# A change to a kernel

A Trainium2 kernel in raw Bass. Each change is traced through the code before it is run; then its result is given, and at the end why.

## The inputs

From the reference program:

~~~python
D_MODEL = 1024
BATCH = 1
SEQ = 256
DEPTH = 1
HEAD_DIM = 64
RMS_EPS = 1e-6
NEG_INF = -1e30
ATTN_SCALE = HEAD_DIM ** -0.5
POOL_WIDTH = 512
POOL_GROUPS = 4
POOL_GROUP_DIM = POOL_WIDTH // POOL_GROUPS
POOL_WINDOWS = (2, 4, 8, 16)
SWA_Q_HEADS = 8
SWA_KV_HEADS = 2
SWA_GROUP = SWA_Q_HEADS // SWA_KV_HEADS
SWA_WINDOW = 128
SWA_BLOCK = 128
SWA_WIDTH = SWA_Q_HEADS * HEAD_DIM
SWA_KV_WIDTH = SWA_KV_HEADS * HEAD_DIM
MOBA_HEADS = 8
MOBA_BLOCK = 256
MOBA_TOPK = 3
MOBA_Q_CHUNK = 64
MOBA_WIDTH = MOBA_HEADS * HEAD_DIM
N_BRANCH = 3
IN_SIZES = (POOL_WIDTH, POOL_WIDTH,
            SWA_WIDTH, SWA_KV_WIDTH, SWA_KV_WIDTH, SWA_WIDTH,
            MOBA_WIDTH, MOBA_WIDTH, MOBA_WIDTH, MOBA_WIDTH,
            N_BRANCH * D_MODEL)
IN_WIDTH = sum(IN_SIZES)
N_FOX_HEADS = 8
N_SB_HEADS = 8
FOX_WIDTH = N_FOX_HEADS * HEAD_DIM
SB_WIDTH = N_SB_HEADS * HEAD_DIM
N_GROUPS = 4
EXPERTS_PER_GROUP = 4
N_EXPERTS = N_GROUPS * EXPERTS_PER_GROUP
TOP_K_EXPERTS = 2
N_MOD = 6
def setup_inputs(seed=0):
    out = dict(first_inputs(seed))
    for name, value in second_inputs(seed + 1).items():
        if name != "x":
            out[name + "_2"] = value
    return out
def setup_inputs(seed=0):
    import zlib
    import numpy as np
    out = dict(_drawn_inputs(seed))
    spreads = {}
    factors = {'sink_logits': 8.0,
     'ada_b_2': 3.33,
     'norm1_g_2': 8.0,
     'b_forget_2': 8.0,
     'norm2_g_2': 5.529,
     'router_group_b_2': 8.0,
     'router_expert_b_2': 8.0,
     'final_g_2': 2.802}
    for name, (base, spread) in spreads.items():
        noise = np.random.default_rng([zlib.crc32(name.encode()), seed]).standard_normal(out[name].shape)
        drawn = base * np.exp(spread * noise) if base else spread * noise
        out[name] = jnp.asarray(drawn.astype(out[name].dtype))
    for name, factor in factors.items():
        out[name] = (out[name] * factor).astype(out[name].dtype)
    return out
~~~

## The kernel

This version passes the check below. Parts that the changes do not touch are left out, as marked.

~~~python
from contextlib import ExitStack
import numpy as np
import concourse.bass as bass
from concourse import mybir
F32 = mybir.dt.float32
F32R = mybir.dt.float32r
I32 = mybir.dt.int32
ALU = mybir.AluOpType
ACT = mybir.ActivationFunctionType
X = mybir.AxisListType.X
LN_EXP, SILU_SET = "natural_log_exp_and_others", "silu_and_others"
P = 128
T = 256
TT = T // P
D = 1024
KD = D // P
HD = 64
W512 = 512
EPS = 1e-6
NEG = -1e30
N_MOD = 6
N_EXPERTS = 16
# ... lines 23 to 25 left out
SLOTS = 64
PAIRS = N_EXPERTS // 2
WINDOWS = (2, 4, 8, 16)
CHUNK = KD * W512
RING = 5
DOUBLED = 4
SPLIT = 4
POOL_FROM = 4
FIRST = ("cv",)
# ... lines 35 to 41 left out
VEC = {}
# ... lines 43 to 48 left out
CON = {}
# ... lines 50 to 72 left out
def plan():
    steps = []
# ... lines 75 to 91 left out
    ada = list(range(2 * N_MOD))
# ... lines 93 to 114 left out
    for name in ("cz", "bz", "az", "ax", "cq", "ck"):
        unit("fm", name, 0)
        if name == "ck":
            unit("mix", 0)
        unit("fm", name, 1)
        if name in ("ax", "ck"):
# ... lines 121 to 127 stand in the diff
    low_due = None
    for n, (u, entering) in enumerate(seq):
        unit_and_heads(u, entering)
# ... lines 131 to 153 left out
    one, two, va, vb = ("wout", 1, 0), ("wout", 1, 1), ("va",), ("vb",)
    def merge_and_out(br, blk):
        first = blk == 1
# ... lines 157 to 220 left out
    for u, n in seq:
# ... lines 222 to 226 left out
        if u == ("tm", "h3", 0):
            steps.append(("y_split_low", "f"))
        if u == ("proj", "f", 0, 1):
            steps.append(("y_split", "s"))
# ... lines 231 to 237 stand in the diff
    steps.append(("scale_router",))
# ... lines 239 to 245 stand in the diff
    unit("logit", 0)
    steps.append(("residual", 0))
    unit("xT", 1, 1)
    unit("pick", 0)
    steps.append(("residual", 1))
    unit("logit", 1)
    steps.append(("scale", 3, 1))
# ... lines 253 to 261 stand in the diff
    split = []
    for s in [s for s in steps if s[0] != "split"]:
        split += [c for c in chunk_of(s) if c[0] != "ada" and c not in split]
    places, before = [], {}
# ... lines 266 to 276 left out
    for m, (place, first_use) in enumerate(places):
        if split[m] in PLACED:
            continue
        for i, q in enumerate(PIECES):
            at = min([place + i * (first_use - place) // (2 * SPLIT)] + [p for p, _ in places[m + 1:m + 2]])
# ... lines 282 to 285 left out
    steps = [x for i, s in enumerate(steps) for x in before.get(i, []) + [s]]
# ... lines 287 to 312 left out
STEPS, CHUNKS = plan()
UNITS = [s[1:] for s in STEPS if s[0] == "unit"]
SILU = ("cz", "bz", "az")
# ... lines 316 to 322 left out
def last_reader(chunk, first=False):
# ... lines 324 to 326 left out
    free, uses, slots, loads = [0] * RING, [0] * RING, [], []
# ... lines 328 to 333 left out
    return slots, loads, uses, sorted((at, s) for s, at in enumerate(free))
SLOTS_OF_CHUNKS, LOADS_OF_SLOT, DENSE_LOADS, SLOTS_LEFT = place_chunks()
# ... lines 336 to 342 left out
SILU_UNITS = [u for u in UNITS if u[0] == "fm" and u[1] in SILU]
SIGMOIDS = [s for s in STEPS if s[0] == "sigmoid"]
NORMS = [s[1:] for s in STEPS if s[0] == "norm"] + [(4, 0), (4, 1)]
HALF_NORMS = [s[1:] for s in STEPS if s[0] == "norm_half"]
XN_NORMS = [s for s in NORMS if s[0] in (0, 2, 3)]
def two_block_kernel(nc, a, out):
# ... lines 349 to 353 left out
    with ExitStack() as ctx:
        def sb(name, shape, dt=F32):
            return ctx.enter_context(nc.sbuf_tensor(name, shape, dt))
        def sem(name):
            return ctx.enter_context(nc.semaphore(name))
# ... lines 359 to 368 left out
        hT, work, mixed, gates, fa_w, fa_hi, x_res, sig, fox_pick = (two_names(n, shape) for n, shape in shared.items())
        as_rounded = lambda ap: bass.AP(rounded[ap.tensor.name], ap.offset, ap.ap)
        was_rounded = lambda ap: as_rounded(ap).bitcast(F32)
# ... lines 372 to 378 left out
        stat = sb("stat", [P, 10, 9])
        hstat = sb("hstat", [P, 2, 12])
        mod = sb("mod", [P, 2 * N_MOD, 4])
        aff = sb("aff", [P, 2, KD])
# ... lines 383 to 394 left out
        xn = gate_tm[:, 0]
        fin_g = sig[:, :, :].rearrange("p h n -> p (h n)")
        fox = sig[0:8, :, :].rearrange("p h n -> p (h n)").rearrange("p (r t) -> p r t", r=4)
        fox_split = sig[0:104, :, :].rearrange("p h n -> p (h n)")[:, 0:384]
        tmp = attn[:, :, :].rearrange("p b n -> p (b n)")[:, D:D + W512]
# ... lines 400 to 407 left out
        pool_x, pool_a, pool_b = (gates[:, n:n + 4, :] for n in (12, 16, 20))
        tm2 = lambda at: work[:, at:at + 1024].rearrange("p (t n) -> p t n", t=TT)
        qm, km, vm, qs = fm4(0), fm4(1024), tm2(2048), fm4(3072)
# ... lines 411 to 432 stand in the diff
            return unit_bank[n % 3] if n < n_late else bank[4 + (n - n_late) % 4]
        cs = lambda name: con[:, CON[name]]
        ident, ones = cs("ident"), cs("ones")
# ... lines 436 to 441 left out
        fin1_loaded = sem("fin1_loaded")
        fin2_loaded = sem("fin2_loaded")
# ... lines 444 to 470 left out
        xn_ready = sem("xn_ready")
        pooled_ready = sem("pooled_ready")
        scores_done = sem("scores_done")
        scores_masked = sem("scores_masked")
# ... lines 475 to 488 left out
        rstd_ready = sem("rstd_ready")
# ... lines 490 to 492 left out
        rounds_ready = sem("rounds_ready")
        dve_chain = sem("dve_chain")
        act_chain = sem("act_chain")
# ... lines 496 to 503 stand in the diff
        combine_ready = sem("combine_ready")
        actT_done = sem("actT_done")
        combT_done = sem("combT_done")
        actT_evicted = sem("actT_evicted")
        slotT_ready = sem("slotT_ready")
        y_high_ready = sem("y_high_ready")
        down_done = sem("down_done")
        gated_ready = sem("gated_ready")
        gated_left = sem("gated_left")
# ... lines 513 to 519 stand in the diff
        def evicted(u):
            return (act_evicted if evictor(u) == "act" else dve_evicted), evict_count(u)
# ... lines 522 to 568 left out
        def _(sp):
# ... lines 570 to 645 left out
            sp.wait_ge(unit_done, UNITS.index(("mix", 1)) + 1)
            load_early(EARLY_PARTS[1:])
            load(0, 0, 0, 1, True)
            sp.wait_ge(scores_masked, 32)
# ... lines 650 to 653 left out
            sp.wait_ge(rounds_ready, 1)
            rounds = sp.value_load(n_rounds[0:1, 0:1], min_val=1, max_val=T // SLOTS)
            with sp.If(rounds > 1):
                with sp.Fori(1, rounds) as r:
# ... lines 658 to 663 stand in the diff
                    sp.wait_ge(out_ready, 2 * t + half + 1)
                    sp.dma_start(out[0][t * P:(t + 1) * P, cols], x_res[:, t, cols]).then_inc(stored, 16)
            sp.wait_ge(stored, 16 * 2 * TT)
        @block.tensor
        def _(pe):
# ... lines 669 to 681 left out
            def wait_piece(n, c, q):
                if last_reader(c, first=True) == n + 1:
                    if low_on_dve(c, q):
                        pe.wait_ge(chunk_split, DVE_LOWS.index((c, q)) + 1)
                    else:
                        pe.wait_ge(chunk_split_pool, POOL_LOWS.index((c, q)) + 1)
# ... lines 688 to 884 left out
            def values(p):
                if p % 4 == 0:
                    pe.wait_ge(*evicted((("tm", "cv", 1), ("bkv",), ("tm", "va", 1), ("tm", "vb", 1))[p // 4]))
# ... lines 888 to 890 left out
                pair = [(h % 2, o_bank[HD * (h % 2):HD * (h % 2) + HD, :], operands(h)[2]) for h in (2 * p, 2 * p + 1)]
                for at, o, v in pair:
                    nc.tensor.matmul(o[:, 0:T], v[0], probT[:, at, 0:T], start=True, stop=False,
                                     skip_group_check=True)
                for at, o, v in pair:
                    last = nc.tensor.matmul(o[:, P:T], v[1], probT[:, at, T:T + P], start=False, stop=True,
                                            skip_group_check=True)
                last.then_inc(o_done, 1)
            def residual(n):
                t, half = n // 2, n % 2
                return nc.tensor.matmul(out_bank[n], ident, x_res[:, t, half * W512:(half + 1) * W512], start=True, stop=True,
                                        skip_group_check=True)
# ... lines 903 to 909 left out
            for s in STEPS:
                if s[0] == "residual":
                    if s[1] == 0:
# ... lines 913 to 921 stand in the diff
                elif s[0] == "unit":
                    unit(n, s[1:], (1,) if begun else (0, 1))
# ... lines 924 to 930 left out
            def scatter(odd, t, half):
                cols = slice(half * W512, (half + 1) * W512)
                for y in (y_high_pair, y_pair):
                    last = nc.tensor.matmul(out_bank[2 * t + half], as_rounded(slotT[odd][:, t * P:(t + 1) * P]),
                                            as_rounded(y[:, cols]), start=False, stop=True, skip_group_check=True)
# ... lines 936 to 963 stand in the diff
                def gate_up(e):
# ... lines 965 to 983 stand in the diff
                for t in range(TT):
                    for half in range(2):
                        last = scatter(1 - odd, t, half)
                last.then_inc(scatter_done, 1)
                pe.wait_ge(act_ready, it * 2 + 1)
                pe.wait_ge(act_ready, it * 2 + 2)
# ... lines 990 to 1000 stand in the diff
                            last = nc.tensor.matmul(gu_bank[e][HD * half:HD * half + HD, :],
                                                    actT[:, k, e * SLOTS:(e + 1) * SLOTS],
                                                    pair_rows(4 + e, odd, k)[:, half * W512:(half + 1) * W512],
                                                    start=k == 0, stop=k == 3, skip_group_check=True)
                    last.then_inc(down_done, 1)
# ... lines 1006 to 1009 left out
            pe.wait_ge(y_ready, rounds * (2 * PAIRS) + 1)
            for t in range(TT):
                scatter(1, t, 0)
            pe.wait_ge(y_ready, rounds * (2 * PAIRS) + 2)
# ... lines 1014 to 1016 left out
        def _(act_e):
            links = [0]
            def link(ins):
                links[0] += 1
                ins.then_inc(act_chain, 1)
                act_e.wait_ge(act_chain, links[0])
# ... lines 1023 to 1142 left out
            def sigmoid(first_tile):
# ... lines 1144 to 1152 left out
            def split(c, q):
# ... lines 1154 to 1158 left out
                if c == ROAMING:
                    if q == 0:
                        act_e.wait_ge(unit_done, last_reader(("proj", "b")))
                    elif q == 2:
                        act_e.wait_ge(*evicted(("proj", "a", 1, 1)))
                elif SPLITS.index(c) >= 2 and q == PIECES[0]:
                    act_e.wait_ge(unit_done, last_reader(SPLITS[SPLITS.index(c) - 2]))
                nc.scalar.activation(as_rounded(high_piece(c, q)), src[:, piece_of(c, q)], ACT.Copy).then_inc(chunk_hi, 1)
            def y_split(br):
                if br == "a":
# ... lines 1169 to 1185 stand in the diff
                nc.scalar.activation(as_rounded(fa_hi[:, :, :]), fa_w[:, :, :], ACT.Copy).then_inc(fa_hi_ready, 1)
            def logf():
                act_e.wait_ge(act_evicted, evict_count(("fa",)))
                link(nc.scalar.activation(fox[:, 1, :], fox[:, 0, :], ACT.Abs))
                link(nc.scalar.activation(fox[:, 2, :], fox[:, 1, :], ACT.Exp, scale=-1.0))
                nc.scalar.activation(fox[:, 1, :], fox[:, 2, :], ACT.Ln, bias=1.0).then_inc(fox_log, 1)
            n = 0
            for s in STEPS:
# ... lines 1194 to 1205 left out
                elif s[0] == "T":
                    turned(2 * s[1])
                    turned(2 * s[1] + 1)
                elif s[0] == "logf":
                    logf()
# ... lines 1211 to 1246 stand in the diff
        def _(pool_e):
            for s in STEPS:
                if s[0] == "split" and not low_on_dve(*s[1:]):
                    _, c, q = s
                    pool_e.wait_ge(chunk_hi, HIGHS.index((c, q)) + 1)
# ... lines 1252 to 1255 left out
        def _(dve):
            v = nc.vector
            links = [0]
            def link(ins):
                links[0] += 1
                ins.then_inc(dve_chain, 1)
                dve.wait_ge(dve_chain, links[0])
# ... lines 1263 to 1267 left out
            v.tensor_tensor(c_wide[:, :, 0], c_tmp[:, 0, :], vec[:, VEC["c"]], ALU.mult).then_inc(c_ready, 1)
            def picks():
# ... lines 1270 to 1274 left out
            def norm_half(n, t):
                s = stat[:, NORMS.index((n, t)), :]
                dve.wait_ge(half_sumsq_ready, HALF_NORMS.index((n, t)) + 1)
                v.tensor_scalar(s[:, 8:9], s[:, 6:7], 1.0 / D, EPS, ALU.mult, ALU.add).then_inc(half_mean_ready, 1)
# ... lines 1279 to 1281 left out
            def scale(n, t):
# ... lines 1283 to 1286 left out
                if (n, t) in HALF_NORMS:
                    dve.wait_ge(half_mean_ready, HALF_NORMS.index((n, t)) + 1)
                    eps = s[:, 8:9]
                v.tensor_scalar(s[:, 1:2], s[:, 0:1], 1.0 / D, eps, ALU.mult, ALU.add).then_inc(ms_ready, 1)
# ... lines 1291 to 1296 left out
                if n == 3:
                    last.then_inc(rstd_ready, 1)
                    return
                link(last)
                rstd = s[:, 7:8]
# ... lines 1302 to 1310 stand in the diff
                        dve.wait_ge(norm_rows_ready, 1)
                        v.scalar_tensor_tensor(xn[:, t, :], x_res[:, t, :], rstd, norm_rows, ALU.mult, ALU.mult)\
                         .then_inc(xn_ready, 1)
# ... lines 1314 to 1316 left out
                    v.tensor_scalar(xn[:, t, :], x_res[:, t, :], rstd, None, ALU.mult).then_inc(xn_ready, 1)
            def unit(n, u):
# ... lines 1319 to 1323 left out
                if kind == "fm":
# ... lines 1325 to 1327 left out
                    v.tensor_tensor(flat(z), b, sig[:, i % 2, :], ALU.mult).then_inc(dve_evicted, 1)
                    return
                dve.wait_ge(unit_done, n + 1)
                if u in HI_UNITS:
                    dve.wait_ge(hi_ready, HI_UNITS.index(u) + 1)
                if kind == "hT" and u[1] == 0:
                    _, _, t, half = u
                    rows, cols = slice(4 * half, 4 * half + 4), slice(t * P, (t + 1) * P)
# ... lines 1336 to 1371 left out
                elif kind == "proj":
# ... lines 1373 to 1377 left out
                    if br not in "cf":
                        link(last)
                        dst, one, two = dict(b="bbc", a="aab", s="ffs")[br]
# ... lines 1381 to 1394 left out
                elif kind == "logit":
                    dve.wait_ge(*evicted(("wout", 2, 1, 1)))
                    last = v.tensor_copy(logit_parts[u[1]], b[:, 0:P])
                elif kind == "pick":
# ... lines 1399 to 1401 left out
                    rstd = stat[:, NORMS.index((3, t)), 7:8]
                    dve.wait_ge(rstd_ready, t + 1)
                    dve.wait_ge(*evicted(("rbias",)))
# ... lines 1405 to 1416 stand in the diff
                dve.wait_ge(*evicted(("fm", "ax", 1)))
                src = pool_x
                for i, w in enumerate(WINDOWS):
# ... lines 1420 to 1431 left out
            def split_low(c, q):
                dve.wait_ge(chunk_hi, HIGHS.index((c, q)) + 1)
# ... lines 1434 to 1436 left out
            def y_split_low(br):
                dve.wait_ge(y_hi, Y_SPLITS.index(br) + 1)
                v.tensor_tensor(as_rounded(y_low[br]), y_low[br], was_rounded(y_high[br]), ALU.subtract).then_inc(y_split_done, 1)
# ... lines 1440 to 1442 left out
            def mods(i):
# ... lines 1444 to 1509 left out
            def logf():
# ... lines 1511 to 1523 left out
                v.tensor_copy(as_rounded(fox_split[HD + 32:HD + 40]), was_rounded(low_at)).then_inc(fox_split_done, 1)
            def ranks(dst, logits, n, scratch):
# ... lines 1526 to 1534 left out
                link(v.tensor_reduce(dst, more, X, ALU.add))
            def scale_router():
                dve.wait_ge(o_done, 16)
# ... lines 1538 to 1543 stand in the diff
                link(v.memset(slotT[1], 0.0))
                v.tensor_copy(as_rounded(slotT[1]), slotT[1]).then_inc(slotT_ready, 1)
            def route():
                dve.wait_ge(*evicted(("pick", 1)))
# ... lines 1548 to 1554 stand in the diff
                 .then_inc(group_shifted, 1)
                rank = rt[:, 150:190].rearrange("p (n e) -> p n e", e=4)
                ranks(rank, logits, fours, 400)
                erank = rank[:, TT:fours]
                top = rt[:, 200:208]
                two = rt[:, 210:242].rearrange("p (n e) -> p n e", e=4)
                v.tensor_scalar(top, rt[:, 150:158], 0.5, None, ALU.is_lt)
# ... lines 1562 to 1567 stand in the diff
                link(v.tensor_tensor(ed, ed, two, ALU.mult))
                link(v.tensor_reduce(esum, ed, X, ALU.add))
                v.reciprocal(gsum, gsum)
                link(v.reciprocal(f, esum))
# ... lines 1572 to 1597 stand in the diff
                    unit(n, s[1:])
# ... lines 1599 to 1618 stand in the diff
                for e in range(2):
# ... lines 1620 to 1645 stand in the diff
                    left = v.tensor_tensor(y_pair[rows, 0:W512], gu_bank[e][0:HD, :], gate_rows[0:HD, 1, 0:W512], ALU.mult)
                    if e == 1:
# ... lines 1648 to 1653 stand in the diff
                    v.tensor_tensor(as_rounded(y_pair[:, cols]), y_pair[:, cols], was_rounded(y_high_pair[:, cols]), ALU.subtract)\
                     .then_inc(y_ready, 1)
# ... lines 1656 to 1663 stand in the diff
                norm(4, t)
def by_partition(w):
    return np.ascontiguousarray(w.reshape(-1, P, w.shape[1]).transpose(1, 0, 2).reshape(P, -1))
def chunk_weights(inp, c):
    if c[0] == "ada":
        w, at = inp["ada_w_2"], c[1] * W512
# ... lines 1670 to 1673 left out
    elif c[0] == "wout":
        w, at = inp[("w_out", "w_out_2")[c[1] - 1]], c[2] * W512
# ... lines 1676 to 1680 left out
    elif c[0] in IN1 or c[0] in IN2:
        w, at = (inp["w_in"], IN1[c[0]]) if c[0] in IN1 else (inp["w_in_2"], IN2[c[0]])
    else:
        w, at = ((inp["w_in"], IN1["gate"]) if c[0][0] == "g" else (inp["w_in_2"], IN2["gate"]))
        at += W512 * int(c[0][1])
    return w[0][:, at:at + W512]
def kernel(**inputs):
# ... lines 1688 to 1690 left out
    columns = lambda v: v.reshape(-1, P).T
# ... lines 1692 to 1719 left out
~~~

## The check

Each version is built for the chip and then run in the instruction-level simulator with its race detector on. The run must end, and the outputs must be finite and agree with the reference within bounds. A version can fail by a data race, a semaphore race, a deadlock, NaN or inf, wrong values, a read of memory that it has not written, or a refusal by the build. The simulator fills memory that was never written with NaN and refuses most reads of bytes that still belong to an earlier tile. The race detector takes semaphore waits and drains, with what follows from them, as order. Queue order serves between TensorE's matmuls and transposes, except in the row-tile case below; on another engine it does not order a compute instruction's write after an earlier compute instruction's read, whatever the distance. It also counts as data races, when nothing orders them, two engines on one PSUM bank and 32-partition quadrant, reads included; two matmuls from different row tiles of one tiling mode into one bank and quadrant; and two Pool instructions in which different Q7 cores both read or both write the same 16 partitions, the cores being counted from each operand's start partition. A wait on an engine's compute instruction covers its earlier compute instructions. Most reads of SBUF or PSUM bytes last written under another tensor's name are refused, padding included.

## Change 1, to the kernel above

~~~diff
--- before.py
+++ after.py
@@ -121,7 +121,7 @@
             some_ada()
         if name == "ax":
             steps += [("picks",), ("pool",)]
-    steps.append(("load_final_g", 0))
+    steps.append(("load_final_g",))
     todo = pairs_of_heads(0)
     seq = [(("fm", "bq", 0), 1), (("fm", "bq", 1), 1), (("bkv",), 1)]
     seq += [(("tm", f"g{i}", t), 2 if (i, t) in ((2, 0), (3, 0), (0, 0)) else 1) for i in (4, 5, 2, 3, 0, 1) for t in range(TT)]
@@ -231,7 +231,7 @@
         if u == ("proj", "f", 1, 0):
             steps.append(("y_split_low", "s"))
     assert not todo
-    steps += [("sigmoid", 8), ("mods", 1), ("load_final_g", 1)]
+    steps += [("sigmoid", 8), ("mods", 1)]
     merge_and_out("s", 2)
     steps += [("norm", 3, 0), ("scale", 3, 0)]
     unit("rbias")
@@ -239,7 +239,7 @@
     unit("wout", 2, 1, 0)
     unit("xT", 0, 0)
     unit("xT", 0, 1)
-    steps += [("norm_half", 3, 1), ("xn", 3, 0), ("zero",)]
+    steps += [("norm_half", 3, 1), ("xn", 3, 0), ("zero",), ("xn_lo", 0)]
     unit("wout", 2, 1, 1)
     steps.append(("norm", 3, 1))
     unit("xT", 1, 0)
@@ -253,9 +253,9 @@
     unit("pick", 1)
     steps += [("xn", 3, 1), ("residual", 2)]
     some_ada()
-    steps.append(("route",))
+    steps += [("route",), ("xn_lo", 1)]
     unit("rank")
-    steps.append(("slots",))
+    steps += [("slots",), ("weigh",)]
     some_ada(mod_only=True)
     steps.append(("residual", 3))
     assert not ada and not ada_due
@@ -411,22 +411,26 @@
         kb2, vb2 = gates[:, 16:20, :], gates[:, 20:24, :].rearrange("p k t -> p (k t)").rearrange("p (t n) -> p t n", t=TT)
         kvs = work[:, 4096:4608]
         soft = mixed[:, 2, 0:3, :].rearrange("p k t -> p (k t)").rearrange("p (b n) -> p b n", b=2)
-        xg = work[:, 0:1024].rearrange("p (k s) -> p k s", k=KD)
-        onehot = work[:, 1024:1280].rearrange("p (t e s) -> p t e s", t=TT, e=2)
-        combine = work[:, 1280:1536].rearrange("p (t e s) -> p t e s", t=TT, e=2)
-        act = work[:, 1536:2048]
-        sil = work[:, 2048:3072].rearrange("p (e f) -> p e f", e=2)
-        actT = work[:, 3072:3584].rearrange("p (k s) -> p k s", k=4)
-        y_pair = work[:, 3584:4608]
+        xg = work[:, 0:2048].rearrange("p (k s) -> p k s", k=KD)
+        onehot = work[:, 2048:2560].rearrange("p (t e s) -> p t e s", t=TT, e=4)
+        act = work[:, 2560:3072]
+        sil = [work[HD:P, 3072:3584], tmp[HD:P, :]]
+        actT = work[:, 3584:4096].rearrange("p (k s) -> p k s", k=4)
+        y_pair = work[:, 4096:5120]
         y_high_pair = x_res[:, 1, :]
-        slotT = [work[:, at:at + T] for at in (4608, 5964)]
-        weight = work[:, 6220:6222]
-        rt = work[:, 4864:5964]
+        slotT = [work[:, at:at + T] for at in (5120, 6136)]
+        rt = work[:, 5376:6136]
+        combine = rt[:, 400:656].rearrange("p (t e s) -> p t e s", t=TT, e=2)
+        weight = work[:, 6392:6394]
+        xn_high = xn
+        xn_low = [fin_g, x_res[:, 0, :]]
+        fin2_g = gates[:, 8:12, :].rearrange("p k t -> p (k t)")
         psum = ctx.enter_context(nc.psum_tensor("psum", [P, 8, W512], F32))
         bank = [psum[:, i, :] for i in range(8)]
         unit_bank, o_bank, score_bank, trans_bank = bank[0:3], bank[3], bank[4:6], bank[6:8]
         out_bank = bank[0:4]
         gu_bank, x_bank = bank[4:6], bank[6:8]
+        FIRST_BANKS = (bank[4], bank[7], bank[5], bank[7])
         norm_rows = psum[:, 4:6, :].rearrange("p h n -> p (h n)")
         n_late = UNITS.index(("wout", 2, 1, 0))
         def unit_bank_of(n):
@@ -496,8 +500,7 @@
         onehot_ready = sem("onehot_ready")
         pos_moved = sem("pos_moved")
         gather_done = sem("gather_done")
-        xg_act = sem("xg_act")
-        xg_dve = sem("xg_dve")
+        xg_ready = [sem(f"xg_ready{q}") for q in range(4)]
         gu_done = sem("gu_done")
         silu_done = sem("silu_done")
         act_ready = sem("act_ready")
@@ -513,7 +516,8 @@
         y_ready = sem("y_ready")
         scatter_done = sem("scatter_done")
         tile_done = sem("tile_done")
-        residuals_done = sem("residuals_done")
+        residual_done = sem("residual_done")
+        xn_lo_ready = sem("xn_lo_ready")
         out_ready = sem("out_ready")
         stored = sem("stored")
         block = ctx.enter_context(nc.Block())
@@ -658,6 +662,8 @@
                     load_some(r * PAIRS, 0, 0, gates_0 + gates_1 + downs)
                     load_some(r * PAIRS + 1, 1, 1, gates_0 + gates_1)
                     load_rest_of_round(r)
+            sp.wait_ge(gu_done, rounds * (2 * PAIRS))
+            sp.dma_start(fin2_g, a["fin2"]).then_inc(fin2_loaded, 16)
             for t in range(TT):
                 for half in range(2):
                     cols = slice(half * W512, (half + 1) * W512)
@@ -913,9 +919,7 @@
                         for m in range(n_late - 3, n_late):
                             pe.wait_ge(*evicted(UNITS[m]))
                     pe.wait_ge(*evicted(("wout", 2, s[1] // 2, 1)))
-                    last = residual(s[1])
-                    if s[1] == 3:
-                        last.then_inc(residuals_done, 1)
+                    residual(s[1]).then_inc(residual_done, 1)
                 if s[0] == "begin":
                     unit(n, s[1:], (0,))
                     begun = True
@@ -936,28 +940,35 @@
                 return last
             def turn_slots(it):
                 pe.wait_ge(combine_ready, it + 1)
-                pe.wait_ge(xg_act, it + 1)
                 for t in range(TT):
                     last = nc.tensor.transpose(x_bank[0][:, t * P:(t + 1) * P],
                                                combine[:, t].rearrange("p e s -> p (e s)"), ident)
                 last.then_inc(combT_done, 1)
-            def gather(it, half, turned=None):
-                pe.wait_ge(onehot_ready, it + 1)
-                if half == 0 and turned is not None:
-                    pe.wait_ge(slotT_ready, turned + 2)
-                for k in range(4):
+            def gather_part(b, q, low):
+                for k in (2 * q, 2 * q + 1):
                     for t in range(TT):
-                        f = (4 * half + k) * P
-                        last = nc.tensor.matmul(x_bank[half][:, k * P:(k + 1) * P], xn[:, t, f:f + P],
-                                                onehot[:, t].rearrange("p e s -> p (e s)"),
-                                                start=t == 0, stop=t == TT - 1)
-                last.then_inc(gather_done, 1)
+                        x = xn_low[t] if low else xn_high[:, t, :]
+                        last = nc.tensor.matmul(b[:, k % 2 * T:(k % 2 + 1) * T], as_rounded(x[:, k * P:(k + 1) * P]),
+                                                as_rounded(onehot[:, t].rearrange("p e s -> p (e s)")),
+                                                start=not low and t == 0, stop=low and t == TT - 1, skip_group_check=True)
+                return last
+            def gather(b, q):
+                gather_part(b, q, False)
+                gather_part(b, q, True).then_inc(gather_done, 1)
             pe.wait_ge(*evicted(("rank",)))
+            pe.wait_ge(*evicted(("ada", 2 * N_MOD - 1)))
+            pe.wait_ge(onehot_ready, 1)
             pe.wait_ge(xn_ready, len(XN_NORMS))
-            gather(0, 0)
-            gather(0, 1)
+            gather_part(FIRST_BANKS[0], 0, False)
+            gather_part(FIRST_BANKS[1], 1, False)
+            pe.wait_ge(xn_lo_ready, TT)
+            gather_part(FIRST_BANKS[0], 0, True).then_inc(gather_done, 1)
+            gather_part(FIRST_BANKS[1], 1, True).then_inc(gather_done, 1)
+            pe.wait_ge(*evicted(("mod", 2 * N_MOD - 1)))
+            gather(FIRST_BANKS[2], 2)
+            pe.wait_ge(xg_ready[1], 1)
+            gather(FIRST_BANKS[3], 3)
             turn_slots(0)
-            pe.wait_ge(*evicted(("mod", 2 * N_MOD - 1)))
             pe.wait_ge(rounds_ready, 1)
             rounds = pe.value_load(n_rounds[0:1, 0:1], min_val=1, max_val=T // SLOTS)
             def expert_pair(it, before, odd):
@@ -965,19 +976,18 @@
                     pair_loaded(pe, 2 * e, it, before, odd)
                     pair_loaded(pe, 2 * e + 1, it, before, odd)
                     for k in range(KD):
-                        if (e, k) == (0, 0):
-                            pe.wait_ge(xg_act, it + 1)
-                        if (e, k) == (0, 4):
-                            pe.wait_ge(xg_dve, it + 1)
+                        if e == 0 and k % 2 == 0:
+                            pe.wait_ge(xg_ready[k // 2], before + 1)
                         for half in range(2):
                             last = nc.tensor.matmul(gu_bank[e][HD * half:HD * half + HD, :],
-                                                    xg[:, k, e * SLOTS:(e + 1) * SLOTS],
+                                                    xg[:, k, (2 * odd + e) * SLOTS:(2 * odd + e + 1) * SLOTS],
                                                     pair_rows(2 * e + half, odd, k),
                                                     start=k == 0, stop=k == KD - 1, skip_group_check=True)
                     last.then_inc(gu_done, 1)
                 pe.wait_ge(gated_ready, it * 2 + 1)
                 gate_up(0)
-                gather(it + 1, 0, it)
+                pe.wait_ge(slotT_ready, it + 2)
+                turn_slots(it + 1)
                 pe.wait_ge(gated_ready, it * 2 + 2)
                 gate_up(1)
                 pe.wait_ge(y_ready, it * 2 + 2)
@@ -990,11 +1000,18 @@
                 for k in range(4):
                     last = nc.tensor.transpose(gu_bank[1][:, k * P:(k + 1) * P], act[:, k * P:(k + 1) * P], ident)
                 last.then_inc(actT_done, 1)
-                gather(it + 1, 1)
+                if odd:
+                    pe.wait_ge(onehot_ready, before + 2)
+                    gather(x_bank[1], 0)
+                    pe.wait_ge(slotT_ready, it + 3)
+                    gather(x_bank[0], 1)
                 pe.wait_ge(actT_evicted, it + 1)
                 for e in range(2):
-                    if e == 1:
-                        turn_slots(it + 1)
+                    if odd and e == 1:
+                        pe.wait_ge(xg_ready[0], before + 2)
+                        gather(x_bank[1], 2)
+                        pe.wait_ge(xg_ready[1], before + 2)
+                        gather(x_bank[0], 3)
                     pair_loaded(pe, 4 + e, it, before, odd)
                     for k in range(4):
                         for half in range(2):
@@ -1169,17 +1186,12 @@
                     act_e.wait_ge(*evicted(("mix", 1)))
                 act_e.wait_ge(o_evicted, dict(a=4, c=4, b=8, f=12, s=16)[br])
                 nc.scalar.activation(as_rounded(y_high[br]), y_low[br], ACT.Copy).then_inc(y_hi, 1)
-            def load_final_g(i):
-                if i == 0:
-                    act_e.wait_ge(*evicted(SILU_UNITS[-1]))
-                    act_e.dma_start(fin_g, a["fin1"]).then_inc(fin1_loaded, 16)
-                else:
-                    act_e.wait_ge(scores_done, 12)
-                    act_e.wait_ge(scores_masked, 24)
-                    act_e.dma_start(fin_g, a["fin2"]).then_inc(fin2_loaded, 16)
+            def load_final_g():
+                act_e.wait_ge(*evicted(SILU_UNITS[-1]))
+                act_e.dma_start(fin_g, a["fin1"]).then_inc(fin1_loaded, 16)
             def xn_scaled(n, t):
                 act_e.wait_ge(rstd_ready, t + 1)
-                nc.scalar.activation(xn[:, t, :], x_res[:, t, :], ACT.Identity,
+                nc.scalar.activation(as_rounded(xn_high[:, t, :]), x_res[:, t, :], ACT.Identity,
                                      scale=stat[:, NORMS.index((n, t)), 7:8]).then_inc(xn_ready, 1)
             def fa_split():
                 act_e.wait_ge(small_loaded, 16 * 3)
@@ -1211,36 +1223,41 @@
                 elif s[0] == "route":
                     act_e.wait_ge(group_shifted, 1)
                     nc.scalar.activation(rt[:, 100:140], rt[:, 100:140], ACT.Exp).then_inc(group_exp, 1)
-            def xg_half(it):
-                act_e.wait_ge(gather_done, it * 2 + 1)
-                for k in range(4):
-                    last = nc.scalar.activation(xg[:, k, :], x_bank[0][:, k * P:(k + 1) * P], ACT.Identity,
-                                                scale=aff[:, 1, k:k + 1],
-                                                bias=mod[:, 6:8, :].rearrange("p c j -> p (c j)")[:, k:k + 1])
-                last.then_inc(xg_act, 1)
-            xg_half(0)
+            def xg_phase(group, q, b):
+                act_e.wait_ge(gather_done, group * 4 + q + 1)
+                for k in (2 * q, 2 * q + 1):
+                    last = nc.scalar.activation(xg[:, k, :], b[:, k % 2 * T:(k % 2 + 1) * T], ACT.Identity,
+                                                scale=aff[:, 1, k:k + 1], bias=mod[:, 6 + k // 4, k % 4:k % 4 + 1])
+                last.then_inc(xg_ready[q], 1)
+            for q in range(3):
+                xg_phase(0, q, FIRST_BANKS[q])
             nc.scalar.preload_act_table_set(SILU_SET)
             act_e.wait_ge(rounds_ready, 1)
             rounds = act_e.value_load(n_rounds[0:1, 0:1], min_val=1, max_val=T // SLOTS)
             with act_e.Fori(0, rounds) as r:
-                with act_e.Fori(0, PAIRS) as pair:
-                    it = r * PAIRS + pair
-                    for e in range(2):
-                        act_e.wait_ge(gu_done, it * 2 + e + 1)
-                        nc.scalar.activation(sil[HD:P, e, :], gu_bank[e][0:HD, :], ACT.Silu).then_inc(silu_done, 1)
-                    act_e.wait_ge(actT_done, it + 1)
-                    nc.scalar.activation(actT.rearrange("p k s -> p (k s)"), gu_bank[1], ACT.Copy)\
-                      .then_inc(actT_evicted, 1)
-                    xg_half(it + 1)
-                    act_e.wait_ge(scatter_done, it + 1)
-                    for half in range(2):
-                        cols = slice(half * W512, (half + 1) * W512)
-                        if half == 0:
-                            act_e.wait_ge(gated_ready, it * 2 + 3)
-                            act_e.wait_ge(gated_left, it + 1)
-                        else:
-                            act_e.wait_ge(gated_ready, it * 2 + 4)
-                        nc.scalar.activation(as_rounded(y_high_pair[:, cols]), y_pair[:, cols], ACT.Copy).then_inc(y_high_ready, 1)
+                with act_e.Fori(0, PAIRS // 2) as two_pairs:
+                    for odd in range(2):
+                        it = r * PAIRS + two_pairs * 2 + odd
+                        group = r * (PAIRS // 2) + two_pairs + 1
+                        for e in range(2):
+                            act_e.wait_ge(gu_done, it * 2 + e + 1)
+                            nc.scalar.activation(sil[e], gu_bank[e][0:HD, :], ACT.Silu).then_inc(silu_done, 1)
+                        act_e.wait_ge(actT_done, it + 1)
+                        nc.scalar.activation(actT.rearrange("p k s -> p (k s)"), gu_bank[1], ACT.Copy)\
+                          .then_inc(actT_evicted, 1)
+                        if odd:
+                            xg_phase(group, 0, x_bank[1])
+                            xg_phase(group, 2, x_bank[1])
+                        act_e.wait_ge(scatter_done, it + 1)
+                        for half in range(2):
+                            cols = slice(half * W512, (half + 1) * W512)
+                            if half == 0:
+                                act_e.wait_ge(gated_ready, it * 2 + 3)
+                                act_e.wait_ge(gated_left, it + 1)
+                            else:
+                                act_e.wait_ge(gated_ready, it * 2 + 4)
+                            nc.scalar.activation(as_rounded(y_high_pair[:, cols]), y_pair[:, cols], ACT.Copy)\
+                              .then_inc(y_high_ready, 1)
             for t in range(TT):
                 norm(4, t)
         @block.gpsimd
@@ -1302,9 +1319,10 @@
                 if n in (1, 4):
                     dve.wait_ge(fin1_loaded if n == 1 else fin2_loaded, 16)
                     x = x_res[:, t, :] if n == 1 else psum[:, 2 * t:2 * t + 2, :].rearrange("p h n -> p (h n)")
+                    g = fin_g if n == 1 else fin2_g
                     for half in range(2):
                         cols = slice(half * W512, (half + 1) * W512)
-                        v.scalar_tensor_tensor(x_res[:, t, cols], x[:, cols], rstd, fin_g[:, cols], ALU.mult, ALU.mult)\
+                        v.scalar_tensor_tensor(x_res[:, t, cols], x[:, cols], rstd, g[:, cols], ALU.mult, ALU.mult)\
                          .then_inc(x1_ready if n == 1 else out_ready, 1)
                 else:
                     if n == 0:
@@ -1405,12 +1423,12 @@
                     v.scalar_tensor_tensor(rt[:, 32 + 4 * t:36 + 4 * t], b[:, 0:4], rstd, rbias[:, 0:4], ALU.mult, ALU.add)
                     last = v.scalar_tensor_tensor(rt[:, 40 + 16 * t:56 + 16 * t], b[:, 4:20], rstd, rbias[:, 4:20], ALU.mult, ALU.add)
                 elif kind == "rank":
-                    pos = rt[:, 300:336].rearrange("p (t e) -> p t e", t=TT)
+                    pos = rt[:, 300:340].rearrange("p (t e) -> p t e", t=TT)
                     sel = rt[:, 0:32].rearrange("p (t e) -> p t e", t=TT)
                     link(v.scalar_tensor_tensor(pos[:, :, 0:16], b[:, 0:32].rearrange("p (t e) -> p t e", t=TT), 1.0,
                                                 sel, ALU.add, ALU.mult))
                     link(v.tensor_scalar(pos[:, :, 0:16], pos[:, :, 0:16], -1.0, None, ALU.add))
-                    v.tensor_scalar(pos[:, :, 16:18], pos[:, :, 0:2], -float(SLOTS), None, ALU.add)
+                    v.tensor_scalar(pos[:, :, 16:20], pos[:, :, 0:4], -float(SLOTS), None, ALU.add)
                     last = v.tensor_reduce(rt[:, 340:341], b[:, 32:48], X, ALU.max)
                 last.then_inc(dve_evicted, 1)
             def pool():
@@ -1538,6 +1556,14 @@
                 link(v.memset(rt_wide, 0.0))
                 v.tensor_tensor(rt_wide[:, :, 0:20], rt_w[:, :, :], aff[:, 1, :].unsqueeze(2).to_broadcast([P, KD, 20]), ALU.mult)\
                  .then_inc(rt_scaled, 1)
+            def xn_lo(t):
+                i = NORMS.index((3, t))
+                dve.wait_ge(rstd_ready, t + 1)
+                dve.wait_ge(xn_ready, XN_NORMS.index((3, t)) + 1)
+                if t == 1:
+                    dve.wait_ge(residual_done, 2)
+                v.scalar_tensor_tensor(as_rounded(xn_low[t]), x_res[:, t, :], stat[:, i, 7:8], was_rounded(xn_high[:, t, :]),
+                                       ALU.mult, ALU.subtract).then_inc(xn_lo_ready, 1)
             def zero():
                 dve.wait_ge(o_done, 16)
                 v.memset(y_pair, 0.0).then_inc(gated_ready, 2)
@@ -1548,7 +1574,6 @@
                 fours = TT + TT * 4
                 logits = rt[:, 32:72].rearrange("p (n e) -> p n e", e=4)
                 shifted = rt[:, 100:140].rearrange("p (n e) -> p n e", e=4)
-                gd, ed = shifted[:, 0:TT], shifted[:, TT:fours]
                 most = rt[:, 80:90]
                 link(v.tensor_reduce(most, logits, X, ALU.max))
                 v.tensor_tensor(shifted, logits, most.unsqueeze(2).to_broadcast([P, fours, 4]), ALU.subtract)\
@@ -1562,6 +1587,12 @@
                 link(v.tensor_scalar(two, erank, 1.5, None, ALU.is_lt))
                 sel = rt[:, 0:32].rearrange("p (n e) -> p n e", e=4)
                 v.tensor_tensor(sel, two, top.unsqueeze(2).to_broadcast([P, 8, 4]), ALU.mult).then_inc(sel_ready, 1)
+            def weigh():
+                fours = TT + TT * 4
+                shifted = rt[:, 100:140].rearrange("p (n e) -> p n e", e=4)
+                gd, ed = shifted[:, 0:TT], shifted[:, TT:fours]
+                top = rt[:, 200:208]
+                two = rt[:, 210:242].rearrange("p (n e) -> p n e", e=4)
                 dve.wait_ge(group_exp, 1)
                 gsum, esum, f = rt[:, 250:252], rt[:, 254:262], rt[:, 264:272]
                 v.tensor_reduce(gsum, gd, X, ALU.add)
@@ -1572,26 +1603,26 @@
                 link(v.tensor_tensor(f, f, top, ALU.mult))
                 link(v.tensor_tensor(f.rearrange("p (t g) -> p t g", t=TT), f.rearrange("p (t g) -> p t g", t=TT),
                                      gsum.unsqueeze(2).to_broadcast([P, TT, 4]), ALU.mult))
-                comb = rt[:, 1000:1036].rearrange("p (t e) -> p t e", t=TT)
+                comb = rt[:, 720:760].rearrange("p (t e) -> p t e", t=TT)
                 for t in range(TT):
                     last = v.tensor_tensor(comb[:, t, 0:16].rearrange("p (g e) -> p g e", e=4), ed[:, 4 * t:4 * t + 4, :],
                                            f[:, 4 * t:4 * t + 4].unsqueeze(2).to_broadcast([P, 4, 4]), ALU.mult)
                 link(last)
-                link(v.tensor_copy(comb[:, :, 16:18], comb[:, :, 0:2]))
+                link(v.tensor_copy(comb[:, :, 16:20], comb[:, :, 0:4]))
             def slots():
                 dve.wait_ge(*evicted(("rank",)))
-                v.tensor_tensor(onehot, iota, columns(pos, 0), ALU.is_equal).then_inc(onehot_ready, 1)
+                v.tensor_tensor(as_rounded(onehot), iota, columns(pos, 0, 4), ALU.is_equal).then_inc(onehot_ready, 1)
                 r = rt[:, 344:348]
                 for i in range(3):
                     last = v.tensor_scalar(r[:, i:i + 1], rt[:, 340:341], SLOTS * (i + 1) + 0.5, None, ALU.is_gt)
                 link(last)
                 link(v.tensor_reduce(r[:, 3:4], r[:, 0:3], X, ALU.add))
                 v.tensor_scalar(n_rounds[:, :], r[:, 3:4], 1.0, None, ALU.add).then_inc(rounds_ready, 1)
-            pos = rt[:, 300:336].rearrange("p (t e) -> p t e", t=TT)
-            comb = rt[:, 1000:1036].rearrange("p (t e) -> p t e", t=TT)
-            iota = cs("iota").unsqueeze(1).unsqueeze(1).to_broadcast([P, TT, 2, SLOTS])
-            def columns(ap, pair):
-                return ap[:, :, bass.ds(pair * 2, 2)].unsqueeze(3).to_broadcast([P, TT, 2, SLOTS])
+            pos = rt[:, 300:340].rearrange("p (t e) -> p t e", t=TT)
+            comb = rt[:, 720:760].rearrange("p (t e) -> p t e", t=TT)
+            iota = cs("iota").unsqueeze(1).unsqueeze(1).to_broadcast([P, TT, 4, SLOTS])
+            def columns(ap, n, width):
+                return ap[:, :, bass.ds(n * width, width)].unsqueeze(3).to_broadcast([P, TT, width, SLOTS])
             n = 0
             for s in STEPS:
                 if s[0] == "unit":
@@ -1599,20 +1630,20 @@
                     n += 1
                 elif s[0] not in ("begin", "residual", "xn", "S", "split", "y_split", "sigmoid", "load_final_g"):
                     dict(norm_half=norm_half, split_low=split_low, y_split_low=y_split_low, fa_split=fa_split, norm=norm, P=probs, T=turned, V=outputs, pool=pool, mods=mods, logf=logf,
-                         zero=zero, scale_router=scale_router, picks=picks, scale=scale, route=route, slots=slots)[s[0]](*s[1:])
-            def xg_half(it):
-                dve.wait_ge(gather_done, it * 2 + 2)
-                for k in range(4, KD):
-                    last = v.tensor_scalar(xg[:, k, :], x_bank[1][:, (k - 4) * P:(k - 3) * P], aff[:, 1, k:k + 1],
-                                           mod[:, 7, k - 4:k - 3], ALU.mult, ALU.add)
-                last.then_inc(xg_dve, 1)
+                         zero=zero, scale_router=scale_router, picks=picks, scale=scale, route=route, slots=slots, weigh=weigh, xn_lo=xn_lo)[s[0]](*s[1:])
+            def xg_phase(group, q, b):
+                dve.wait_ge(gather_done, group * 4 + q + 1)
+                for k in (2 * q, 2 * q + 1):
+                    last = v.tensor_scalar(xg[:, k, :], b[:, k % 2 * T:(k % 2 + 1) * T], aff[:, 1, k:k + 1],
+                                           mod[:, 6 + k // 4, k % 4:k % 4 + 1], ALU.mult, ALU.add)
+                last.then_inc(xg_ready[q], 1)
             dve.wait_ge(rounds_ready, 1)
             rounds = dve.value_load(n_rounds[0:1, 0:1], min_val=1, max_val=T // SLOTS)
-            def combined(it, pair, first=False):
+            def combined(it, pair, odd, first=False):
                 if not first:
                     dve.wait_ge(combT_done, it)
-                dve.wait_ge(onehot_ready, it + 1)
-                v.tensor_tensor(combine, onehot, columns(comb, pair), ALU.mult).then_inc(combine_ready, 1)
+                v.tensor_tensor(combine, was_rounded(onehot)[:, :, 2 * odd:2 * odd + 2, :], columns(comb, pair, 2), ALU.mult)\
+                 .then_inc(combine_ready, 1)
             def slots_turned(it, odd):
                 dve.wait_ge(combT_done, it + 1)
                 turned = x_bank[0][:, 0:T]
@@ -1620,26 +1651,31 @@
                     v.tensor_reduce(weight[HD:P, e:e + 1], turned[e * SLOTS:(e + 1) * SLOTS, :], X, ALU.add)
                 v.tensor_scalar(as_rounded(slotT[odd]), turned, 0.0, None, ALU.not_equal).then_inc(slotT_ready, 1)
                 dve.wait_ge(slotT_ready, it + 2)
-            combined(0, 0, True)
-            xg_half(0)
+            dve.wait_ge(onehot_ready, 1)
+            combined(0, 0, 0, True)
             slots_turned(0, 0)
+            xg_phase(0, 3, FIRST_BANKS[3])
             dve.wait_ge(gated_ready, 2)
-            dve.wait_ge(residuals_done, 1)
+            dve.wait_ge(residual_done, 4)
             v.tensor_copy(as_rounded(y_high_pair), y_pair).then_inc(y_high_ready, 2)
             dve.wait_ge(y_high_ready, 2)
             v.tensor_tensor(as_rounded(y_pair), y_pair, was_rounded(y_high_pair), ALU.subtract).then_inc(y_ready, 2)
-            def expert_pair(it, pair, odd):
-                dve.wait_ge(gather_done, it * 2 + 2)
-                dve.wait_ge(combine_ready, it + 1)
-                v.tensor_tensor(onehot, iota, columns(pos, pair + 1), ALU.is_equal).then_inc(onehot_ready, 1)
-                combined(it + 1, pair + 1)
+            def expert_pair(it, group, two_pairs, odd):
+                pair = two_pairs * 2 + odd
+                if odd:
+                    dve.wait_ge(gather_done, group * 4 + 4)
+                    dve.wait_ge(combine_ready, it + 1)
+                    v.tensor_tensor(as_rounded(onehot), iota, columns(pos, two_pairs + 1, 4), ALU.is_equal).then_inc(onehot_ready, 1)
+                    dve.wait_ge(onehot_ready, group + 2)
+                combined(it + 1, pair + 1, 1 - odd)
                 for e in range(2):
                     dve.wait_ge(silu_done, it * 2 + e + 1)
-                    v.scalar_tensor_tensor(act[e * SLOTS:(e + 1) * SLOTS, :], sil[HD:P, e, :], weight[HD:P, e:e + 1],
+                    v.scalar_tensor_tensor(act[e * SLOTS:(e + 1) * SLOTS, :], sil[e], weight[HD:P, e:e + 1],
                                            gu_bank[e][HD:P, :], ALU.mult, ALU.mult).then_inc(act_ready, 1)
-                xg_half(it + 1)
+                dve.wait_ge(scatter_done, it + 1)
                 slots_turned(it + 1, 1 - odd)
-                dve.wait_ge(scatter_done, it + 1)
+                if odd:
+                    xg_phase(group + 1, 1, x_bank[0])
                 for e in range(2):
                     dve.wait_ge(down_done, it * 2 + e + 1)
                     rows = slice(e * SLOTS, (e + 1) * SLOTS)
@@ -1648,6 +1684,8 @@
                         left.then_inc(gated_left, 1)
                     v.tensor_tensor(y_pair[rows, W512:D], gu_bank[e][HD:P, :], gate_rows[HD:P, 1, W512:D], ALU.mult)\
                      .then_inc(gated_ready, 1)
+                    if odd and e == 0:
+                        xg_phase(group + 1, 3, x_bank[0])
                 for half in range(2):
                     cols = slice(half * W512, (half + 1) * W512)
                     dve.wait_ge(y_high_ready, it * 2 + half + 3)
@@ -1656,8 +1694,8 @@
             with dve.Fori(0, rounds) as r:
                 with dve.Fori(0, PAIRS // 2) as two_pairs:
                     for odd in range(2):
-                        expert_pair(r * PAIRS + two_pairs * 2 + odd, two_pairs * 2 + odd, odd)
-                dve.wait_ge(onehot_ready, r * PAIRS + PAIRS + 1)
+                        expert_pair(r * PAIRS + two_pairs * 2 + odd, r * (PAIRS // 2) + two_pairs, two_pairs, odd)
+                dve.wait_ge(onehot_ready, r * (PAIRS // 2) + PAIRS // 2 + 1)
                 v.tensor_scalar(pos, pos, -float(SLOTS), None, ALU.add).then_inc(pos_moved, 1)
                 dve.wait_ge(pos_moved, r + 1)
             for t in range(TT):
~~~

### Trace

1. Hunks in order.
   - Plan: `load_final_g` loses its index. Steps `xn_lo` 0 and 1 and `weigh` are added.
   - Buffers: `xg` is 2048 wide, `onehot` covers four experts, `sil` is a list, and `rt`, `comb`, `combine`, `slotT` and `weight` move. New names are `xn_high`, `xn_low`, `fin2_g` and `FIRST_BANKS` (banks 4, 7, 5, 7).
   - Semaphores: four `xg_ready`, plus `residual_done` and `xn_lo_ready`.
   - SP: loads `fin2_g` after the last gate/up.
   - PE: each residual increments; gathers run by quarter q, in a high and a low part, once per two pairs. `turn_slots` moves.
   - ACT: `xg_phase` replaces `xg_half`, and the pair loop is unrolled by two.
   - DVE: `pos` and `comb` are 20 wide per tile; `xn_lo`, `weigh`, `xg_phase` and a new `expert_pair` order are added.

2. First banks. `n_late` is at `("wout", 2, 1, 0)`, and late units rotate over banks 4 to 7. The printed order is wout210:4, xT00:5, xT01:6, wout211:7, xT10:4, logit0:5, xT11:6, pick0:7, logit1:4, pick1:5. The body of `some_ada` is left out. If it places two units, they take 6 and 7, rank takes 4 and the last mod takes 5. That fits the waits: rank evicted before bank 4, ada before bank 7, mod before bank 5. Bank 7 is reused for q=3 after `pe.wait_ge(xg_ready[1], 1)`. Nothing printed contradicts it.

3. Gather arithmetic, q=0 in bank 4. Each of k=0 and k=1 writes 256 fp32 columns, so together they fill one 2 KiB bank. The flags are `start=not low and t == 0, stop=low and t == TT - 1, skip_group_check=True`. `gather_part(b, q, False)` issues, in order:
   - k=0, t=0, start: columns 0:256 overwritten, their bits set.
   - k=0, t=1: added to columns 0:256.
   - k=1, t=0, start: columns 256:512 overwritten.
   - k=1, t=1: added to columns 256:512.

   What does the third do to columns 0:256? The Trainium skill's PSUM page states that a `first_mm` matmul clears the written-bits, not the data, of the whole 2 KiB bank over the quadrants it writes. The output spans all 128 partitions, so the bits of 0:256 are now clear while the k=0 sum is still there.

4. The low part follows with start False throughout. For k=0, t=0 the bits of 0:256 are clear, so this matmul overwrites the high sum with the low product; t=1 adds to that. For k=1 the bits are set, and low is correctly added to high. Hence k=0 keeps only the low product. The old code had `start=t == 0, stop=t == TT - 1` and finished both t of one k before the next k's start, so a later clear did no harm. Here k=0 is still open when k=1 starts.

5. Does any path escape? The first two quarters call the high parts separately, in banks 4 and 7, and each call still holds two starts in one bank. `gather(b, q)` runs high then low for all the rest. So k=0, 2, 4 and 6 are damaged in every group. Other shared banks differ: in `gate_up` and down the two halves sit on partitions 0:64 and 64:128, different quadrants, so their starts do not meet.

6. Size of the damage. `xn_low` is x·rstd minus `was_rounded(xn_high)`, a rounding residue. For four of eight k blocks, `xg` becomes about the `mod` bias alone, and half the expert input features are lost. Values stay finite.

7. Gather and `xg` counts. `onehot_ready` is 1 after `slots`, and each odd pair adds one, giving group+2. PE waits `before + 2`; the lines that form `before` are left out, and its other uses fit group. Group 0 ends with `gather_done` 4; the first odd pair's ACT phase 0 waits 1*4+0+1=5, and DVE phases 1 and 3 wait 6 and 8. ACT then DVE raise `xg_ready[1]`, the second only after PE passed the first and gathered again, so the order is fixed.

8. Could bank 6 be read while rewritten? `turn_slots(it + 1)` waits `slotT_ready` it+2: 1 from `scale_router`, 2 after `slots_turned(0)`. The odd pair's q=1 gather waits it+3, which follows `slots_turned(it+1)`. DVE reads q=3 from bank 6, and the next turn follows `gate_up(0)`, whose k=6 wait needs `xg_ready[3]`. Closed there.

9. Could the odd pair deadlock? PE gathers q0 and q1 after transposing `act`. ACT evicts `actT`, then takes phase 0. DVE takes `slots_turned`, then phase 1. PE issues down e=0, then q2 and q3 after those phases, then down e=1. DVE takes phase 3 after down e=0. No wait in this chain depends on a later one. At the round's last odd pair, `two_pairs + 1` = 4 reads `pos` columns 16:20, which now exist, and `comb` pair 8 reads 16:18.

10. New storage. `xn_lo(1)` writes `x_res[:, 0, :]` after `residual_done` 2 and the second xn. The later overwrite of `x_res[:, 1, :]` by `y_high_pair` follows `combT_done` 1, which PE reaches only past `xn_lo_ready` 2, and `residual_done` 4. `xn_low[0]` lies on `sig`, one of the two-named tensors. It is written and read through `as_rounded`. `weight` now ends at column 6394 of `work` against 6222 before; the tensor's width is left out, so no bound can be formed. `rt` is 760 wide and `comb` ends at 760. `combine` 400:656 misses `pos`, 340:348 and `comb`.

11. `fin2_g` is loaded after `gu_done` reaches rounds*16, and DVE waits `fin2_loaded` 16. The earlier users of `gates[:, 8:12]` are left out; printed lines show no clash.

12. Weighing. The written-bit loss is met on every schedule, from the first gather on. `skip_group_check=True` on those matmuls suggests that the group check stays silent, and no race is involved. The unseen `work` width is a possible earlier refusal, but nothing printed supports it. The forecast is finite outputs with wrong expert contributions.

Verdict before the run: it gives wrong values (chance of passing: 5 in 100).

### Result

The version failed with a data race.

~~~text
RaceCondition: Single-core race (core 0)
WRITE(work) without proper synchronization with prior op READ(work) which is DVE instruction #594, but this WRITE is only synchronized with DVE instructions through #593.
Prior Instruction I-6513 : DVE TensorScalarPtr wait:S[silu_done]>=R[DVE_tmp_6510] out=[dt.float32@work_set+2560:[[6656, 64], [1, 512]]] in=[dt.float32@work_set+429056:[[6656, 64], [1, 512]], dt.float32@work_set+432376:[[6656, 64], [1, 1]], dt.float32@psum_set+264192:[[4096, 64], [1, 512]]] op0=AluOpType.mult reverse0=False op1=AluOpType.mult reverse1=False apply_transpose=False is_tensor_scalar_addr=False is_scalar_tensor_tensor=True is_tensor_tensor_scan=False negate_second_output=False  update:S[act_ready]++1
Current Instruction I-6522 : DVE TensorReduce wait:S[combT_done]>=R[DVE_tmp_6519] out=[dt.float32@work_set+432376:[[6656, 64], [1, 1]]] in=[dt.float32@psum_set+3072:[[4096, 64], [1, 256]]] op=AluOpType.add axis=AxisListType.X 
~~~

## Trying a fix

The prior instruction is the e=0 product that reads `weight`: 432376 = 64*6656 + 6392. The current one is the first reduce of `slots_turned(it + 1, 1 - odd)`, rewriting that column. Its `combT_done` comes from `turn_slots(it + 1)`, and `scatter_done` from scatters before PE's `act_ready` waits, so neither covers the products. Previously `xg_half(it + 1)` waited for `gather_done`, raised after those waits; the change replaced it with the `scatter_done` wait before `slots_turned`. The repair needs both products finished: DVE must wait `act_ready` it*2+2 before the reduces, which covers both `weight` columns. Separately, steps 3 to 5 hold: the second start in a bank clears the first k's written-bits before its low part. Finishing one k before starting its neighbour keeps both sums.

~~~diff
--- before.py
+++ after.py
@@ -945,15 +945,17 @@
                                                combine[:, t].rearrange("p e s -> p (e s)"), ident)
                 last.then_inc(combT_done, 1)
-            def gather_part(b, q, low):
-                for k in (2 * q, 2 * q + 1):
-                    for t in range(TT):
-                        x = xn_low[t] if low else xn_high[:, t, :]
-                        last = nc.tensor.matmul(b[:, k % 2 * T:(k % 2 + 1) * T], as_rounded(x[:, k * P:(k + 1) * P]),
-                                                as_rounded(onehot[:, t].rearrange("p e s -> p (e s)")),
-                                                start=not low and t == 0, stop=low and t == TT - 1, skip_group_check=True)
+            def gather_part(b, k, low):
+                for t in range(TT):
+                    x = xn_low[t] if low else xn_high[:, t, :]
+                    last = nc.tensor.matmul(b[:, k % 2 * T:(k % 2 + 1) * T], as_rounded(x[:, k * P:(k + 1) * P]),
+                                            as_rounded(onehot[:, t].rearrange("p e s -> p (e s)")),
+                                            start=not low and t == 0, stop=low and t == TT - 1, skip_group_check=True)
                 return last
-            def gather(b, q):
-                gather_part(b, q, False)
-                gather_part(b, q, True).then_inc(gather_done, 1)
+            def gather(b, q, high_begun=False):
+                if not high_begun:
+                    gather_part(b, 2 * q, False)
+                gather_part(b, 2 * q, True)
+                gather_part(b, 2 * q + 1, False)
+                gather_part(b, 2 * q + 1, True).then_inc(gather_done, 1)
             pe.wait_ge(*evicted(("rank",)))
             pe.wait_ge(*evicted(("ada", 2 * N_MOD - 1)))
@@ -961,8 +963,8 @@
             pe.wait_ge(xn_ready, len(XN_NORMS))
             gather_part(FIRST_BANKS[0], 0, False)
-            gather_part(FIRST_BANKS[1], 1, False)
+            gather_part(FIRST_BANKS[1], 2, False)
             pe.wait_ge(xn_lo_ready, TT)
-            gather_part(FIRST_BANKS[0], 0, True).then_inc(gather_done, 1)
-            gather_part(FIRST_BANKS[1], 1, True).then_inc(gather_done, 1)
+            gather(FIRST_BANKS[0], 0, True)
+            gather(FIRST_BANKS[1], 1, True)
             pe.wait_ge(*evicted(("mod", 2 * N_MOD - 1)))
             gather(FIRST_BANKS[2], 2)
@@ -1674,4 +1676,5 @@
                                            gu_bank[e][HD:P, :], ALU.mult, ALU.mult).then_inc(act_ready, 1)
                 dve.wait_ge(scatter_done, it + 1)
+                dve.wait_ge(act_ready, it * 2 + 2)
                 slots_turned(it + 1, 1 - odd)
                 if odd:
~~~

The products raise `act_ready` twice per pair, so it*2+2 is reached by DVE itself without needing another engine, and no deadlock follows. Each k now receives its high and low products before another start clears the bank's bits, while `gather_done` still rises once per quarter. The recounted bank, `slotT`, `onehot` and `xg` waits close. The main risks are a later race behind the first one and the left-out users of `gates[:, 8:12]`. Chance of passing: 80 in 100.

The patched version passed the check.

The run confirms that the patched version passes; it was not run on a chip. The `act_ready` wait cures the race. Neither hunk was tested alone, so the loss of written-bits is unproven by run. The high products of k=1 and k=3 no longer precede the `xn_lo_ready` wait. "without needing another engine" is false: each product waits for ACT's `silu_done`. The `gates[:, 8:12]` risk rested on left-out lines.

## Why change 1 failed

The check states that, outside TensorE, queue order does not order a compute instruction's write after an earlier compute instruction's read. Before the change, `gather(it + 1, 1)` raised its count after PE's `act_ready` waits, and DVE waited for it before `slots_turned`. The old `turn_slots(it + 1)` also stood after those waits, so the `combT_done` wait inside `slots_turned` covered the products as well. The change removed the first cover and lost the second by moving `turn_slots(it + 1)` up, behind `gate_up(0)`. Chip harm is not shown by the run: the Trainium skill's PSUM page calls the queue strict FIFO, and its VectorE page measures stale reads after writes, which is a different order from this write after a read.

The trace in hindsight. The forecast named the wrong failure: a data race stopped the run, while step 12, which said "no race is involved" of the written-bit loss, forecast only wrong values. Steps 8 and 9 visited the moved `turn_slots` and the order "DVE takes `slots_turned`, then phase 1", but step 8 asked only about bank 6 and step 9 only about deadlock. Step 8 also misnamed a source: the first `slotT_ready` count comes from `zero`, not from `scale_router`; the count itself is right. Step 10 treated `weight` only as a matter of width. No step asked what orders its overwrite after its last reader, which tracing `scatter_done` and `combT_done` back on PE would have answered.

The written-bit finding of steps 3 to 5 stands by the PSUM page. Its wrong values were not seen, since the race came first.

To carry over. When a change removes a wait or moves its producer earlier, list every reused buffer whose overwrite comes after that wait, per-partition scalars included, and trace whether the remaining semaphores imply that its last read finished, even where reader and writer share the DVE queue.
